# A change to a kernel

A Trainium2 kernel in raw Bass. Each change is traced through the code before it is run; then its result is given, and at the end why.

## The inputs

From the reference program:

~~~python
D_MODEL = 1024
BATCH = 1
SEQ = 512
DEPTH = 2
DEC_BATCH = 1
DEC_SEQ = 64
PAST_LEN = 256
CHUNK = 64
Q_BLOCK = 128
N_EVEN = (DEPTH + 1) // 2
N_ODD = DEPTH // 2
DEEP_ALPHA = (2.0 * DEPTH) ** 0.25
DEEP_BETA = (8.0 * DEPTH) ** -0.25
EPS = 1e-6
D_FF = 2816
GDN_H = 4
GDN_DK = 128
GDN_DV = 128
GDN_CONV = 4
GDN_QKV = GDN_H * (2 * GDN_DK + GDN_DV)
MLA_H = 4
MLA_NOPE = 128
MLA_ROPE = 64
MLA_V = 128
MLA_Q_LORA = 256
MLA_KV_LORA = 128
MLA_SCALE = (MLA_NOPE + MLA_ROPE) ** -0.5
ROPE_THETA = 10000.0
OFF_Z = GDN_QKV
OFF_B = OFF_Z + GDN_H * GDN_DV
OFF_A = OFF_B + GDN_H
OFF_QA = OFF_A + GDN_H
OFF_KVA = OFF_QA + MLA_Q_LORA
IN_COLS = OFF_KVA + MLA_KV_LORA + MLA_ROPE
MIX_OUT = GDN_H * GDN_DV + MLA_H * MLA_V
S5_M = 16
S5_G = D_MODEL // S5_M
S5_P = 64
kernel_name = 'hybrid_streaming_gdn_mla_s5'
~~~

The reference program's inputs, by name, type and shape:

~~~text
x_prompt: float32 [1, 512, 1024]
x_sample: float32 [1, 64, 1024]
c_prompt: float32 [1, 1024]
c_sample: float32 [1, 1024]
cache_mla_latent: float32 [1, 1, 256, 128]
cache_mla_krope: float32 [1, 1, 256, 64]
state_gdn: float32 [1, 1, 4, 128, 128]
state_gdn_conv: float32 [1, 1, 3, 1536]
state_s5_re: float32 [1, 1, 64, 64]
state_s5_im: float32 [1, 1, 64, 64]
w_ada: float32 [2, 1024, 9216]
b_ada: float32 [2, 9216]
ln_g: float32 [2, 3, 1024]
ln_b: float32 [2, 3, 1024]
w_ff_in: float32 [2, 2, 1024, 5632]
w_ff_out: float32 [2, 2, 2816, 1024]
w_mix_in: float32 [1, 1024, 2504]
gdn_conv_w: float32 [1, 4, 1536]
gdn_a_log: float32 [1, 4]
gdn_dt_bias: float32 [1, 4]
gdn_norm_w: float32 [1, 128]
mla_q_norm: float32 [1, 256]
mla_w_q_b: float32 [1, 256, 768]
mla_kv_norm: float32 [1, 128]
mla_w_kv_b: float32 [1, 128, 1024]
w_mix_out: float32 [1, 1024, 1024]
s5_lambda_re: float32 [1, 64, 64]
s5_lambda_im: float32 [1, 64, 64]
s5_log_dt: float32 [1, 64]
s5_b_re: float32 [1, 64, 64, 16]
s5_b_im: float32 [1, 64, 64, 16]
s5_c_re: float32 [1, 64, 16, 64]
s5_c_im: float32 [1, 64, 16, 64]
s5_d: float32 [1, 1024]
s5_w_glu: float32 [1, 1024, 1024]
s5_w_out: float32 [1, 1024, 1024]
~~~

## The kernel

This version passes the check below. Parts that the changes do not touch are left out, as marked.

~~~python
from contextlib import ExitStack
import numpy as np
import concourse.bass as bass
from concourse import mybir
F32 = mybir.dt.float32
F32R = mybir.dt.float32r
ALU = mybir.AluOpType
ACT = mybir.ActivationFunctionType
AX = mybir.AxisListType
P = 128
D = 1024
KD = D // P
SEQ, DEC = 512, 64
TOKENS = SEQ + DEC
HALF = TOKENS // 2
# ... lines 16 to 18 left out
ALPHA = (2.0 * 2) ** 0.25
EPS = 1e-6
# ... lines 21 to 24 left out
SQ = 4
# ... lines 26 to 41 left out
MLA_SCALE = float((128 + 64) ** -0.5)
C_EPS = 0
# ... lines 44 to 49 left out
C_RNS = C_ALOG + 1
C_RNB = C_RNS + 1
C_OEPS = C_RNB + 1
C_HPI = C_OEPS + 1
C_LNS = C_HPI + 1
C_LNB = C_LNS + 1
NCOLS = C_LNB + 1
# ... lines 57 to 69 left out
class Chain:
    def __init__(self, eng, sem):
        self.eng, self.sem, self.n = eng, sem, 0
    def step(self, ins):
        self.n += 1
        ins.then_inc(self.sem, 1)
        self.eng.wait_ge(self.sem, self.n)
def trunk(nc, i, o):
    stack = ExitStack()
    sem = lambda name: stack.enter_context(nc.semaphore(name))
# ... lines 80 to 106 left out
    ident = re("ident", [P, P])
    mean_w = re("mean_w", [P, P])
# ... lines 109 to 116 left out
    cols = re("cols", [P, NCOLS])
# ... lines 118 to 120 left out
    c_act = rt("c_act", [P, 2, D])
    ada_w = rt("ada_w", [P, 2, 2, D])
    ada_out = rt("ada_out", [P, 2, D])
    uf = nc.alloc_sbuf_tensor_at("uf", [P, KD, TOKENS], F32, offset=A0)
    u_f32 = nc.alloc_sbuf_tensor_at("u_f32", [P, KD, TOKENS], F32, offset=U0 + KD * TOKENS * 4)
    def ln_scratch(n, at):
        hi = A0 + at * TOKENS * 4
        lo = hi + HS * TOKENS * 4
        return (nc.alloc_sbuf_tensor_at(f"sq{n}", [P, SQ, HALF], F32, offset=hi),
                nc.alloc_sbuf_tensor_at(f"ln_std{n}", [P, 2, HALF], F32, offset=lo),
                nc.alloc_sbuf_tensor_at(f"ln_rstd{n}", [P, 2, HALF], F32, offset=lo + TOKENS * 4))
    ln_tail = ln_scratch("_tail", SEGS[1][1])
    ln_front = (nc.alloc_sbuf_tensor_at("sq_front", [P, SQ, HALF], F32, offset=A0),
                nc.alloc_sbuf_tensor_at("ln_std_front", [P, 2, HALF], F32, offset=A0 + 2 * TOKENS * 4),
                nc.alloc_sbuf_tensor_at("ln_rstd_front", [P, 2, HALF], F32, offset=A0 + 3 * TOKENS * 4))
    def ln_tiles(n):
        return ln_front if n == 4 else ln_tail
# ... lines 138 to 142 left out
    ada_w1 = nc.alloc_sbuf_tensor_at("ada_w1", [P, KD, D], F32, offset=A0)
    ps = nc.alloc_psum_tensor("ps", [P, 8, 512], F32)
    def pair(n, width=HALF):
        return ps[:, 2 * n:2 * n + 2, 0:width]
    s_in = sem("conditioning_loaded")
    s_in2 = sem("conditioning_loaded_again")
    s_cst = sem("constants_loaded")
    s_w0 = [sem(f"first_modulation_weights_{n}") for n in range(4)]
    s_w1 = [sem(f"second_modulation_weights_{n}") for n in range(4)]
    s_ada_w = [sem(f"modulation_weights_{n}") for n in range(2)]
    s_ada_c = sem("conditioning_ready")
    s_late = sem("late_constants_loaded")
    s_ada_t = sem("modulation_tile_summed")
    s_mod0 = sem("first_modulation_row_summed")
    s_mod1 = sem("second_modulation_row_summed")
    s_raw = [sem(f"weight_block_loaded_{n}") for n in range(NS)]
    s_whi = sem("weight_hi_ready")
    s_wlo = sem("weight_lo_ready")
    s_blk = sem("block_product_done")
    s_bh = sem("first_half_product_done")
    s_ra = sem("first_half_residual_ready")
    s_evac = sem("block_banks_free")
    s_sg = sem("silu_ready")
    s_hh = sem("hidden_hi_ready")
    s_hl = sem("hidden_ready")
    s_ts = sem("ln_tile_sum_ready")
    s_mean = sem("ln_mean_ready")
    s_cen = sem("ln_centred")
# ... lines 171 to 176 stand in the diff
    s_sv = sem("u_scales_ready")
    s_uhi = sem("u_hi_ready")
    s_up = sem("u_ready")
    s_x = sem("x_ready")
    s_dve = sem("vector_step")
    s_act = sem("scalar_step")
    s_out = sem("outputs_stored")
    first = {}
    n = 0
    for name, count in STREAM:
        first[name] = n
        n += count
    n_blocks = n
    done = lambda name: first[name] + dict(STREAM)[name]
    WIDTH = []
    for name, count in STREAM:
        w_ = (SEGS[int(name[-1])][1] * P if name[:3] == "out" else KD * P if name in ("mix_out", "s5_out") else BLOCK)
        WIDTH += [1536, 1024] if name == "mla" else [w_] * count
    def stream_load(sp, name, src):
        for b in range(dict(STREAM)[name]):
            g = first[name] + b
            if g >= NS:
                sp.wait_ge(s_blk, g - NS + 1)
            sp.dma_start(w_raw[:, g % NS, 0:WIDTH[g]], src(b)).then_inc(s_raw[g % NS], 16)
    def split_hi(act, g):
# ... lines 202 to 205 left out
    def split_lo(dve, g):
        if g >= n_blocks:
            return
        dve.wait_ge(s_raw[g % NS], 16 * (g // NS + 1))
        dve.wait_ge(s_whi, g + 1)
        dve.tensor_tensor(w_lo[:, g % NS, 0:WIDTH[g]], w_raw[:, g % NS, 0:WIDTH[g]],
                          w_hi[:, g % NS, 0:WIDTH[g]].bitcast(F32), ALU.subtract).then_inc(s_wlo, 1)
# ... lines 213 to 223 left out
    def weights(g, tiles, kk):
        return [w[:, g % NS, 0:kk * tiles * P].rearrange("p (k m c) -> p k m c", k=kk, m=tiles) for w in (w_hi, w_lo)]
    def keep_warm(pe, bank_, count):
        w = w_hi[:, first["mla"] % NS, :]
# ... lines 228 to 231 left out
    def product(pe, name, b, tiles, kk, mov_hi, mov_lo, ready=None):
        g, hi, lo = first[name] + b, tile_of(mov_hi), tile_of(mov_lo)
        wh, wl = weights(g, tiles, kk)
        pe.wait_ge(s_wlo, g + 1)
        if g >= 2:
            pe.wait_ge(s_evac, g - 1)
        for m_ in range(tiles):
            for k in range(kk):
                if ready is not None and m_ == 0:
                    ready(k)
                mm = three(pe, pair(2 * (b % 2) + m_), wh[:, k, m_, :], wl[:, k, m_, :],
                           halves(hi(k)), halves(lo(k)), k == 0, k == kk - 1)
        mm.then_inc(s_blk, 1)
    def half_step(pe, g, b, tiles, kk, hi, lo, a, k):
        wh, wl = weights(g, tiles, kk)
        for m_ in range(tiles):
            mm = three_half(pe, pair(2 * (b % 2) + m_)[:, a, :], wh[:, k, m_, :], wl[:, k, m_, :],
                            halves(hi(k))[:, a, :], halves(lo(k))[:, a, :], k == 0, k == kk - 1)
        return mm
    def head(pe, name, n):
        g, hi, lo = first[name], tile_of(u_hi), tile_of(u_lo)
        pe.wait_ge(s_wlo, g + 1)
        if n:
            pe.wait_ge(s_ra, 2 * n)
        for k in range(KD):
            wait_u_half(pe, n, 0, k)
            half_step(pe, g, 0, 2, KD, hi, lo, 0, k)
            if n and k == 1:
                late_mean(pe, n - 1, 1)
        if n:
# ... lines 262 to 267 stand in the diff
                if b == 0:
                    wait_u_half(pe, n, 1, k)
                mm = half_step(pe, g + b, b, 2, KD, hi, lo, 1, k)
            mm.then_inc(s_blk, 1)
    def tail(pe, name, n, kk, mov_hi, mov_lo):
        g, hi, lo = first[name] + KD - 2, tile_of(mov_hi), tile_of(mov_lo)
        for b in range(2):
            pe.wait_ge(s_wlo, g + b + 1)
            pe.wait_ge(s_evac, g + b - 1)
            if b:
                mean_of_sum(pe, n, 1)
            for k in range(kk):
                mm = half_step(pe, g + b, b, 1, kk, hi, lo, 0, k)
            mm.then_inc(s_bh, 1)
        mean_of_sum(pe, n, 0)
        for k in range(kk):
            if k == 4:
                late_mean(pe, n, 0)
            if k == 5:
                square_sums(pe, n, 0)
# ... lines 288 to 293 stand in the diff
        for b in range(KD - 2):
            product(pe, name, b, 1, kk, mov_hi, mov_lo, ready if b == 0 else None)
        tail(pe, name, n, kk, mov_hi, mov_lo)
    def ffn_sync(sp, f):
        for s, (j0, n) in enumerate(SEGS):
            win, wout = i["w_in"][f], i[f"w_out{s}"][f]
            stream_load(sp, f"in{f}{s}", lambda b: win[j0 + b, :, :])
            stream_load(sp, f"out{f}{s}", lambda b: wout[b, :, :])
    def ffn_tensor(pe, f):
        n_ln = (0, 2, 3, 5)[f]
        for s, (j0, n) in enumerate(SEGS):
            name = f"in{f}{s}"
            if s == 0:
                head(pe, name, n_ln)
            for b in range(0 if s else 2, n):
                product(pe, name, b, 2, KD, u_hi, u_lo)
            h0 = FT * f + j0
            hidden = lambda k: pe.wait_ge(s_hl, h0 + (n - 2 if k == 0 else n)) if k in (0, n - 2) else None
            if s == 0:
                for b in range(KD):
                    product(pe, f"out{f}{s}", b, 1, n, h_hi, h_lo, hidden if b == 0 else None)
            else:
                out_tensor(pe, f"out{f}{s}", n_ln, n, h_hi, h_lo, hidden)
    def ffn_scalar(act, f):
        for s, (j0, n) in enumerate(SEGS):
            g0 = first[f"in{f}{s}"]
            for b in range(n):
                split_hi(act, g0 + b + 2)
                act.wait_ge(s_blk, g0 + b + 1)
                act.activation(halves(sg[:, b % 2, :]), pair(2 * (b % 2)), ACT.Silu).then_inc(s_sg, 1)
            g1 = first[f"out{f}{s}"]
# ... lines 325 to 330 left out
    def ffn_vector(dve, f):
        site = (0, 2, 3, 5)[f]
        stages = s5_parameter_stages_vector(dve) if f == 2 else {}
        for s, (j0, n) in enumerate(SEGS):
            g0, h0 = first[f"in{f}{s}"], FT * f + j0
            for b in range(n):
                split_lo(dve, g0 + b + 2)
                dve.wait_ge(s_sg, h0 + b + 1)
                dve.tensor_tensor(halves(hf[:, b % 2, :]), pair(2 * (b % 2) + 1), halves(sg[:, b % 2, :]),
# ... lines 340 to 350 left out
            if s == 0:
                gate_vector(dve, site)
                for b in range(KD):
                    split_lo(dve, first[f"out{f}0"] + b + 2)
# ... lines 355 to 360 left out
    def residual_part(dve, site, b, lo, hi, st):
        a = lo // HALF
        return dve.scalar_tensor_tensor(out=x[:, b, lo:hi], in0=pair(2 * (b % 2))[:, a, lo - a * HALF:hi - a * HALF],
                                        scalar=res_gate[:, site, b, st:st + 1], in1=x[:, b, lo:hi], op0=ALU.mult,
                                        op1=ALU.add)
    def residual(dve, name, site, b):
        dve.wait_ge(s_blk, first[name] + b + 1)
        residual_part(dve, site, b, 0, HALF, 0)
        residual_second_half(dve, site, b)
    def residual_second_half(dve, site, b):
        residual_part(dve, site, b, HALF, SEQ, 0)
        residual_part(dve, site, b, SEQ, TOKENS, 1).then_inc(s_evac, 1)
    def out_vector(dve, name, n, stages={}):
        g1 = first[name]
        for b in range(KD - 2):
            split_lo(dve, g1 + b + 2)
            residual(dve, name, n, b)
            if b in stages:
                stages[b]()
        ln_vector(dve, name, n)
    def half(t, k, a):
        return t[:, k, a * HALF:a * HALF + HALF]
    SUM_STEPS = KD - 2
    def mean_of_sum(pe, n, a):
        pe.wait_ge(s_ts, SUM_STEPS * n + (SUM_STEPS if a == 0 else SUM_STEPS - 1))
        pe.matmul(pair(1)[:, a, :], mean_w[:, :], tile_sum(n)[:, a * HALF:a * HALF + HALF], start=True, stop=False)
    def mean_tile(pe, k, a):
        return pe.matmul(pair(1)[:, a, :], mean_w[:, :], half(x, k, a), start=False, stop=k == KD - 1)
    def late_mean(pe, n, a):
        if a == 0:
            pe.wait_ge(s_ra, 2 * n + 2)
        else:
            pe.wait_ge(s_evac, done(LN_NAMES[n]))
        for k in range(KD - 1 if a == 0 else KD - 2, KD):
            m = mean_tile(pe, k, a)
        m.then_inc(s_mean, 1)
    def square_sums(pe, n, a):
# ... lines 398 to 405 stand in the diff
        g_next = done(name)
        sq, ln_std, _ = ln_tiles(n)
        for a in range(2):
            split_hi(act, g_next + a)
            for k in range(KD):
                act.wait_ge(s_cen, ln_count(n, a, k))
                if a or k >= SQ:
# ... lines 413 to 419 stand in the diff
            for k in range(KD):
                act.wait_ge(s_nrm, ln_count(n, a, k))
                act.activation(half(x, k, a), half(x, k, a), ACT.Identity, scale=ln_g[:, n, k:k + 1],
                               bias=ln_b[:, n, k:k + 1]).then_inc(s_x, 1)
    def u_full(n):
        return uf if n == 4 else u_f32
    def u_scalar(act, n, a, between={}):
        act.wait_ge(s_sv, n + 1)
        if n == 4:
            act.wait_ge(s_blk, done("out21"))
        lo, hi = (0, HALF) if a == 0 else (HALF, SEQ)
        for k in range(KD):
            if k in between:
                between[k]()
            if n:
                act.wait_ge(s_nrm, ln_count(n - 1, a, k))
            act.activation(u_full(n)[:, k, lo:hi], x[:, k, lo:hi], ACT.Identity, scale=u_scale[:, n, k, 0:1],
                           bias=u_shift[:, n, k, 0:1]).then_inc(s_uf, 1)
            if n != 4:
                wait_modulated(act, n, a, k)
                act.activation(half(u_hi, k, a), half(u_f32, k, a), ACT.Copy).then_inc(s_uhi, 1)
    def u_sample(dve, n, k):
        if n:
            dve.wait_ge(s_nrm, ln_count(n - 1, 1, k))
        dve.tensor_scalar(span(u_full(n)[:, k, :], 1), span(x[:, k, :], 1), u_scale[:, n, k, 1:2],
                          u_shift[:, n, k, 1:2], ALU.mult, ALU.add).then_inc(s_us, 1)
# ... lines 446 to 450 left out
    def u_gpsimd(pool, n):
        for a in range(2):
            for k in range(KD):
                pool.wait_ge(s_uhi, ln_count(nth(n), a, k))
                pool.tensor_tensor(half(u_lo, k, a), half(u_f32, k, a), half(u_hi, k, a).bitcast(F32),
                                   ALU.subtract).then_inc(s_up, 1)
    def sum_gpsimd(pool, n):
        for b in range(1, KD - 2):
            pool.wait_ge(s_evac, first[LN_NAMES[n]] + b + 1)
            if b >= 2:
                pool.wait_ge(s_ts, SUM_STEPS * n + b - 1)
            pool.tensor_tensor(tile_sum(n)[:, :], x[:, 0, :] if b == 1 else tile_sum(n)[:, :], x[:, b, :],
                               ALU.add).then_inc(s_ts, 1)
        pool.wait_ge(s_ra, 2 * n + 1)
        pool.wait_ge(s_ts, SUM_STEPS * n + SUM_STEPS - 1)
        pool.tensor_tensor(tile_sum(n)[:, 0:HALF], tile_sum(n)[:, 0:HALF], half(x, KD - 2, 0),
                           ALU.add).then_inc(s_ts, 1)
    def wait_u_half(eng, n, a, k):
        eng.wait_ge(s_up, ln_count(nth(n), a, k))
    def wait_u(eng, n):
        wait_u_half(eng, n, 1, KD - 1)
    def ln_vector(dve, name, n):
        g_next = done(name)
        ln_std, ln_rstd = ln_tiles(n)[1:]
        if n < NMOD - 1:
            scale_vector(dve, n + 1)
        dve.wait_ge(s_bh, 2 * n + 1)
        residual_part(dve, n, KD - 2, 0, HALF, 0).then_inc(s_ra, 1)
        split_lo(dve, g_next)
        dve.wait_ge(s_bh, 2 * n + 2)
        residual_part(dve, n, KD - 1, 0, HALF, 0).then_inc(s_ra, 1)
        for a in range(2):
            if a:
                for b in range(KD - 2, KD):
                    dve.wait_ge(s_blk, first[name] + b + 1)
                    residual_second_half(dve, n, b)
            dve.wait_ge(s_mean, 2 * n + a + 1)
            for k in range(KD):
                dve.tensor_tensor(half(x, k, a), half(x, k, a), pair(1)[:, a, :], ALU.subtract).then_inc(s_cen, 1)
# ... lines 490 to 500 stand in the diff
            return
        u_sample(dve, n + 1, KD - 1)
        wait_modulated(dve, n + 1)
        dve.wait_ge(s_nrm, ln_count(n, 1, KD - 1))
        for k in range(KD):
            dve.tensor_scalar(x[:, k, :], x[:, k, :], ln_g[:, n, k:k + 1], ln_b[:, n, k:k + 1],
                              ALU.mult, ALU.add).then_inc(s_x, 1)
        dve.wait_ge(s_x, KD * (n + 1))
    def ada_product(dve, w, t, st, n):
        flat = mod[:, :, :, :].rearrange("p c k b -> p (c k) b")
        ts = slice(t, t + 1) if isinstance(t, int) else bass.ds(t, 1)
        return dve.scalar_tensor_tensor(out=ada_out[:, n % 2, :], in0=w, scalar=1.0, in1=c_act[:, st, :],
                                        op0=ALU.mult, op1=ALU.mult,
                                        accum_out=flat[:, ts, st:st + 1].rearrange("p a b -> p (a b)"))
    def ada_sync(sp):
        sp.dma_start(c_col[:, :, :], i["c_col"]).then_inc(s_in, 16)
        sp.dma_start(c_act[:, :, :], i["c"]).then_inc(s_in, 16)
        for j in range(4):
            sp.dma_start(ada_w0[:, 2 * j:2 * j + 2, :, :],
                         i["w_ada0"][:, 2 * j:2 * j + 2, :, :]).then_inc(s_w0[j], 16)
            sp.dma_start(ada_w1[:, 2 * j:2 * j + 2, :], i["w_ada"][:, 2 * j:2 * j + 2, :]).then_inc(s_w1[j], 16)
    def conditioning_scalar(act, loaded, again):
        act.wait_ge(loaded, 16 if again else 32)
        if not again:
            act.activation(c_col[:, :, :], c_col[:, :, :], ACT.Silu)
# ... lines 526 to 556 left out
    def with_bias(dve, c, src):
        bias = b_ada[:, c, :].rearrange("p (k b) -> p k b", b=1).broadcast_to([P, KD, 2])
        return dve.tensor_tensor(mod[:, c, :, :], src, bias, ALU.add)
# ... lines 560 to 573 left out
    def gate_vector(dve, n):
        dve.wait_ge(s_ada_t, 2 * KD * (3 * n + 1))
        chains["dve"].step(with_bias(dve, 3 * n + 2, mod[:, 3 * n + 2, :, :]))
        w = 1.0 if n % 3 == 1 else 0.5
        chains["dve"].step(dve.tensor_scalar(res_gate[:, n, :, :], mod[:, 3 * n + 2, :, :], 1.0, w / ALPHA,
                                             ALU.add, ALU.mult))
    def scale_vector(dve, n):
        link = chains["dve"].step
        shift, scale = mod[:, 3 * n, :, :], mod[:, 3 * n + 1, :, :]
# ... lines 583 to 585 left out
        link(with_bias(dve, 3 * n + 1, scale))
        if n == 0:
            dve.tensor_scalar(u_scale[:, 0, :, :], scale, 1.0, None, ALU.add)
# ... lines 589 to 591 left out
        g = ln_g[:, n - 1, :].rearrange("p (k b) -> p k b", b=1).broadcast_to([P, KD, 2])
        b = ln_b[:, n - 1, :].rearrange("p (k b) -> p k b", b=1).broadcast_to([P, KD, 2])
        link(dve.tensor_scalar(scale, scale, 1.0, None, ALU.add))
        dve.tensor_tensor(u_scale[:, n, :, :], scale, g, ALU.mult)
        link(dve.tensor_tensor(u_shift[:, n, :, :], scale, b, ALU.mult))
# ... lines 597 to 635 left out
    M_SLOT = (first["mla"] + 1) % NS
    assert WIDTH[first["mla"] + 1] * 4 + 2 * BYTES <= BLOCK * 4
# ... lines 638 to 640 left out
    ru3.at = U0 + HEADS * TOKENS * 4
    sqo = ru3("sqo", [P, HEADS, TOKENS])
    ru3.at = U0 + 14 * TOKENS * 4
# ... lines 644 to 655 left out
    rt3.at = PP0
# ... lines 657 to 700 left out
    g_in = first["mix_in"]
    g_mla = first["mla"]
# ... lines 703 to 706 left out
    def mix_gpsimd(pool):
# ... lines 708 to 713 left out
        pool.wait_ge(s_blk, g_mla)
# ... lines 715 to 722 left out
    def late_pair(ti):
        return pair(ti % 2)
    def wait_late_tile(eng, ti):
        if ti % 2 == 0:
            eng.wait_ge(s_ld, ti // 2 + 1)
        else:
            eng.wait_ge(s_blk, g_in + LATE + ti // 2 + 1)
    def mix_in_tensor(pe):
# ... lines 731 to 734 left out
        for ti in range(LATE_TILES):
# ... lines 736 to 746 left out
            mm.then_inc(s_blk if m_ else s_ld, 1)
# ... lines 748 to 758 left out
    def mix_in_scalar(act):
        def evacuate(src, t):
            act.activation(xp[:, t:t + 1, 3:3 + HALF], src[:, 0:1, :], ACT.Copy)
            act.activation(xp[:, t:t + 1, 3 + HALF:3 + SEQ], src[:, 1:2, 0:SEQ - HALF], ACT.Copy)
            return act.activation(xp[:, t:t + 1, SEQ + 6:PADW], src[:, 1:2, SEQ - HALF:HALF], ACT.Copy)
# ... lines 764 to 768 left out
        for b in range(LATE):
            split_hi(act, g_in + b + 2)
            act.wait_ge(s_blk, g_in + b + 1)
            if b == 0:
                wait_u(act, 1)
            for m_ in range(2):
                last = evacuate(pair(2 * (b % 2) + m_), 2 * b + m_)
# ... lines 776 to 810 left out
    def mix_in_vector(dve):
# ... lines 812 to 816 left out
        def conv(t):
            if t >= 2:
                dve.wait_ge(s_qkv, t - 1)
            for a in range(CONV):
                wcol = cols[:, C_CONV + 4 * t + a:C_CONV + 4 * t + a + 1]
                if a:
                    dve.wait_ge(s_conv, 4 * t + a)
                    ins = dve.scalar_tensor_tensor(out=ctmp[:, t % 2, 0:W], in0=xp[:, t, a:a + W],
# ... lines 825 to 829 left out
        for b in range(LATE):
            split_lo(dve, g_in + b + 2)
# ... lines 832 to 834 left out
        for b in range(LATE, 6):
            split_lo(dve, g_in + b + 2)
# ... lines 837 to 840 left out
        split_lo(dve, g_in + 8)
        norm_start(dve)
        norm_inverse(dve, 0)
        split_lo(dve, g_in + 9)
        for j in range(4):
            norm_apply(dve, j)
        split_lo(dve, g_in + 10)
# ... lines 848 to 852 left out
        split_lo(dve, g_in + 11)
# ... lines 854 to 872 left out
    def norm_sum(pe, n_):
        pe.wait_ge(s_nsq, n_ + 1)
        j = n_ if n_ < 8 else (0, 0, 1)[n_ - 8]
        for a in range(2):
            m = pe.matmul(pair(2)[0:16, a, :], onecol[:, 15 - j:31 - j], halves(norm_buffer(n_))[:, a, :],
                          start=n_ in (0, 8), stop=n_ in (7, 10))
        m.then_inc(s_nss, 1)
    def norm_std(act, part):
        if part == 0:
            act.wait_ge(s_nss, 8)
            act.activation(halves(rn[0:8, :]), pair(2)[0:8], ACT.Sqrt, bias=cols[0:8, C_RNB:C_RNB + 1],
                           scale=cols[0:8, C_RNS:C_RNS + 1]).then_inc(s_nst, 1)
        else:
            act.wait_ge(s_nss, 11)
            act.activation(halves(rn[32:34, :]), pair(2)[0:2], ACT.Sqrt, bias=cols[0:2, C_LNB:C_LNB + 1],
                           scale=cols[0:2, C_LNS:C_LNS + 1]).then_inc(s_nst, 1)
    def norm_inverse(dve, part):
        dve.wait_ge(s_nst, part + 1)
        r = rn[0:8, :] if part == 0 else rn[32:34, :]
        dve.reciprocal(r, r).then_inc(s_rn, 1)
    SPREAD_PAIR = (2, 3, 2, 3, 2, 3, 3, 2, 3, 2)
    SPREAD_FREE = (0, 0, 1, 2, 3, 4, 6, 5, 7, 8)
    def norm_spread(pe, j):
# ... lines 896 to 901 left out
        for a in range(2):
            m = pe.matmul(pair(SPREAD_PAIR[j])[:, a, :], ident[r, c:c + 1].broadcast_to([r.stop - r.start, P]),
                          halves(rn[r, :])[:, a, :], start=True, stop=True)
        m.then_inc(s_rb, 1)
    def norm_apply(dve, j):
        dve.wait_ge(s_rb, j + 1)
        spread = pair(SPREAD_PAIR[j])
        if j < 8:
            ins = dve.tensor_tensor(halves(qkv[:, j, :]), halves(qkv[:, j, :]), spread, ALU.mult)
        elif j == 8:
            for m_ in range(2):
                ins = dve.scalar_tensor_tensor(out=halves(qa[:, m_, :]), in0=halves(qa[:, m_, :]),
                                               scalar=cols[:, C_QN + m_:C_QN + m_ + 1], in1=spread,
                                               op0=ALU.mult, op1=ALU.mult)
        else:
            ins = dve.scalar_tensor_tensor(out=halves(ckv[:, 0:TOKENS]), in0=halves(kvraw[:, :]),
                                           scalar=cols[:, C_KVN:C_KVN + 1], in1=spread,
                                           op0=ALU.mult, op1=ALU.mult)
        ins.then_inc(s_ru, 1)
    def gates_first(act):
        step = lambda ins, n_: (ins.then_inc(s_ga, 1), act.wait_ge(s_ga, n_))
        act.wait_ge(s_gv, 1)
        step(act.activation(rows[0:4, :], misc[64:68, :], ACT.Sigmoid), 1)
        step(act.activation(t1[0:4, :], misc[96:100, :], ACT.Identity, bias=cols[96:100, C_DT:C_DT + 1]), 2)
        step(act.activation(t2[0:4, :], t1[0:4, :], ACT.Abs), 3)
    def gates_softplus(act):
        step = lambda ins, n_: (ins.then_inc(s_ga, 1), act.wait_ge(s_ga, n_))
        step(act.activation(t2[0:4, :], t2[0:4, :], ACT.Exp, scale=-1.0), 4)
        step(act.activation(t2[0:4, :], t2[0:4, :], ACT.Ln, bias=1.0), 5)
        step(act.activation(cols[0:4, C_ALOG:C_ALOG + 1], cols[0:4, C_ALOG:C_ALOG + 1], ACT.Exp), 6)
    def gates_second(act):
        step = lambda ins, n_: (ins.then_inc(s_ga, 1), act.wait_ge(s_ga, n_))
        act.wait_ge(s_gv, 5)
        step(act.activation(rows[32:36, :], gcum[0:4, :], ACT.Copy), 7)
        step(act.activation(t3[0:4, :], gcum[0:4, :], ACT.Exp), 8)
        step(act.activation(rows[96:100, :], t1[0:4, :], ACT.Exp), 9)
# ... lines 938 to 944 left out
    def gates_decay(dve):
# ... lines 946 to 949 left out
        chains["dve"].step(dve.tensor_scalar(t1[0:4, :], t1[0:4, :], cols[0:4, C_ALOG:C_ALOG + 1], -1.0, ALU.mult,
# ... lines 951 to 954 left out
        dve.tensor_tensor(t1[0:4, :].rearrange("p (c t) -> p c t", t=CH),
                          g3[:, :, CH - 1:CH].broadcast_to([4, 9, CH]), g3, ALU.subtract).then_inc(s_gv, 1)
# ... lines 957 to 965 left out
    def norms_tensor(pe):
# ... lines 967 to 969 left out
        for b, t0, n_ in BLK:
            m = pe.transpose(ps[0:n_, b // 4, (b % 4) * P:(b % 4) * P + P], rows[:, t0:t0 + n_], ident[:, :])
        m.then_inc(s_ct, 1)
    def bank(n_, rows_=P, width=P):
# ... lines 974 to 983 left out
    def gdn_tensor(pe):
        def gram(b, t0, n_):
# ... lines 986 to 993 left out
            for h in range(HEADS):
                m = pe.matmul(bank(0, P, n_)[:, h, :], ident[0:4, h:h + 1].broadcast_to([4, P]),
# ... lines 996 to 1007 left out
            for i_, f in ((3, k), (4, v)):
                for h in range(HEADS):
                    m = pe.transpose(bank(i_, n_)[:, h, :], f(h), ident[:, :])
                m.then_inc(s_g1[w], 1)
            keep_warm(pe, 7, 6)
        def first_product(b, n_, lv):
# ... lines 1014 to 1020 left out
            for h in range(HEADS):
                m = pe.matmul(bank(level_banks(w)[0], n_, n_)[:, h, :], cm[0:n_, h, 0:n_],
                              zi[0:n_, h, 0:n_] if lv else ident[0:n_, 0:n_], start=True, stop=True)
# ... lines 1024 to 1076 left out
    def gdn_scalar(act):
        def keyed(b, n_):
# ... lines 1079 to 1084 left out
            for h in range(HEADS):
                act.activation(kp[0:n_, h, :], bank(3, n_)[:, h, :], ACT.Copy, scale=col(2, h))
            for h in range(HEADS):
                act.activation(kd[0:n_, 4 * b + h, :], bank(3, n_)[:, h, :], ACT.Copy, scale=col(3, h))
            act.wait_ge(s_g1[w], 5 * j + 5)
            for h in range(HEADS):
                ins = act.activation(vp[0:n_, h, :], bank(4, n_)[:, h, :], ACT.Copy, scale=col(0, h))
            ins.then_inc(s_kv[w], 1)
        act.wait_ge(s_col, 1)
        for j_, blocks in enumerate(PAIRS_OF_BLOCKS):
            for b, t0, n_ in blocks:
# ... lines 1096 to 1098 left out
                act.activation(dl[0:n_, :, 0:n_], dl[0:n_, :, 0:n_], ACT.Exp, scale=-1.0).then_inc(s_de[w], 1)
# ... lines 1100 to 1121 left out
    def gdn_vector(dve):
        link = chains["dve"].step
        mask = lambda m_, n_: masks[0:n_, m_:m_ + 1, 0:n_].broadcast_to([n_, HEADS, n_])
        def scaled(b, t0, n_):
# ... lines 1126 to 1141 left out
            for h in range(HEADS):
                ins = dve.scalar_tensor_tensor(out=dl[0:n_, h, 0:n_], in0=bank(1, n_, n_)[:, h, :], scalar=col(0, h),
# ... lines 1144 to 1159 left out
        def start(b, n_):
# ... lines 1161 to 1163 left out
            one = ident[0:n_, 0:n_].rearrange("p (a c) -> p a c", a=1).broadcast_to([n_, HEADS, n_])
# ... lines 1165 to 1185 left out
        dve.wait_ge(s_blk, g_mla)
# ... lines 1187 to 1245 left out
    def chunk_next_state(dve, c):
# ... lines 1247 to 1250 left out
        for h in range(HEADS):
            ins = dve.scalar_tensor_tensor(out=st[:, s, h, :], in0=st[:, s, h, :], scalar=ge[:, h, c:c + 1],
# ... lines 1253 to 1292 left out
    def onorm_std(act):
        act.wait_ge(s_nss, 15)
        act.activation(halves(ostd[0:4, :]), pair(2)[0:4], ACT.Sqrt, bias=cols[0:4, C_OEPS:C_OEPS + 1],
                       scale=1.0 / P).then_inc(s_nst, 1)
# ... lines 1297 to 1302 left out
    def onorm_sums(pe):
        pe.wait_ge(s_oc, 9)
        for h in range(HEADS):
            pe.wait_ge(s_nsq, 11 + h + 1)
            for a in range(2):
                m = pe.matmul(pair(2)[0:16, a, :], onecol[:, 15 - h:31 - h], halves(sqo[:, h, :])[:, a, :],
                              start=h == 0, stop=h == 3)
            m.then_inc(s_nss, 1)
    def onorm_spread(pe):
        pe.wait_ge(s_rn, 3)
        for h in range(HEADS):
# ... lines 1314 to 1317 left out
            for a in range(2):
                m = pe.matmul(pair(GATED_PAIR[h])[:, a, :], ident[0:4, h:h + 1].broadcast_to([4, P]),
                              halves(oinv[0:4, :])[:, a, :], start=True, stop=True)
            m.then_inc(s_rb, 1)
    def onorm_vector(dve):
        dve.wait_ge(s_zs, 1)
        for h in range(HEADS):
            dve.wait_ge(s_nsq, 11 + h + 1)
            dve.scalar_tensor_tensor(out=og[:, h, :], in0=og[:, h, :], scalar=cols[:, C_NORMW:C_NORMW + 1],
                                     in1=zg[:, h, :], op0=ALU.mult, op1=ALU.mult).then_inc(s_zs, 1)
        dve.wait_ge(s_nst, 3)
        dve.reciprocal(oinv[0:4, :], ostd[0:4, :]).then_inc(s_rn, 1)
# ... lines 1330 to 1333 left out
        for h in range(HEADS):
            dve.wait_ge(s_rb, 10 + h + 1)
            dve.wait_ge(s_zs, h + 2)
            dve.tensor_tensor(halves(og[:, h, :]), halves(og[:, h, :]), pair(GATED_PAIR[h]), ALU.mult).then_inc(s_ru, 1)
# ... lines 1338 to 1369 left out
    def mla_tensor(pe):
# ... lines 1371 to 1373 left out
        for m_ in range(6):
# ... lines 1375 to 1379 left out
            for k in range(2):
                mm = three(pe, pair(QUERY_PAIR[m_]), wq[0][:, k, m_, :], wq[1][:, k, m_, :],
                           halves(cq_hi[:, k, :]), halves(cq_lo[:, k, :]), k == 0, k == 1)
            mm.then_inc(s_mp if m_ < 5 else s_blk, 1)
# ... lines 1384 to 1388 left out
        for h in range(HEADS):
            pe.wait_ge(s_ru, 10 + h + 1)
            mm = three(pe, pair(GATED_PAIR[h], KPAD // 2), wkv[0][:, h * P:h * P + P], wkv[1][:, h * P:h * P + P],
                       kh[0], kh[1], True, True)
            mm.then_inc(s_mp, 1)
        for t in range(7):
# ... lines 1395 to 1398 left out
            mm.then_inc(s_mp if t < 6 else s_blk, 1)
        pe.wait_ge(s_evac, g_mla + 2)
        pe.wait_ge(s_late, 32)
        for n_, (w, src) in enumerate(((swap[:, 0, :], qr[:, 0, :]), (swap[:, 0, :], qr[:, 1, :]),
                                       (swap[0:64, 1, :], misc[0:64, :]), (swap[0:64, 2, :], misc[0:64, :]))):
            for a in range(2):
                mm = pe.matmul(pair(n_)[:, a, :], w, halves(src)[:, a, :], start=True, stop=True)
# ... lines 1406 to 1409 left out
        for n in range(NU + 3):
# ... lines 1411 to 1421 left out
            if 2 <= n < NU + 2:
# ... lines 1423 to 1427 left out
                for t in range(-(-nk // P)):
                    w = min(P, nk - t * P)
                    mm = pe.transpose(ps[0:w, 2 + u % 2, t * P:t * P + nq], pp[0:nq, u % 3, t * P:t * P + w],
                                      ident[0:nq, 0:nq])
# ... lines 1432 to 1443 left out
    def mla_scalar(act):
        for m_ in range(6):
            act.wait_ge(s_mp if m_ < 5 else s_blk, m_ + 1 if m_ < 5 else g_mla + 1)
            dst = qn[:, m_, :] if m_ < 4 else qr[:, m_ - 4, :]
            act.activation(halves(dst), pair(QUERY_PAIR[m_]), ACT.Copy).then_inc(s_me if m_ < 5 else s_evac, 1)
# ... lines 1449 to 1452 left out
        for h in range(HEADS):
            act.wait_ge(s_mp, 6 + h)
            act.activation(kn[:, h, :].rearrange("p (a t) -> p a t", a=2), pair(GATED_PAIR[h], KPAD // 2),
                           ACT.Copy).then_inc(s_me, 1)
        act.wait_ge(s_ol, 4)
        for t in range(7):
            act.wait_ge(s_mp if t < 6 else s_blk, 10 + t if t < 6 else g_mla + 2)
            act.activation(vt[:, t, :], ps[:, VALUE_BANK[t], :], ACT.Copy).then_inc(s_me if t < 6 else s_evac, 1)
        split_hi(act, g_mla + 3)
        for n in range(NU + 3):
            if n < NU:
# ... lines 1464 to 1467 left out
                act.activation(pp[0:nq, n % 3, 0:nk], score(n, nq, 0, nk), ACT.Exp, bias=sm[0:nq, 1, n:n + 1],
                               scale=MLA_SCALE, accum_out=sm[0:nq, 2, n:n + 1]).then_inc(s_sx, 1)
# ... lines 1470 to 1488 left out
    def mla_vector(dve):
        link = chains["dve"].step
        split_lo(dve, g_mla + 2)
        split_lo(dve, g_mla + 3)
        dve.wait_ge(s_rope, 32)
        for j in range(2):
            dve.wait_ge(s_rp, j + 1)
            link(dve.tensor_tensor(halves(rtmp[:, :]), pair(j), halves(rope[:, 1, :]), ALU.mult))
# ... lines 1497 to 1500 left out
        link(dve.tensor_tensor(halves(kr[:, 0:TOKENS]), pair(2), halves(rope[:, 0, :]), ALU.mult))
        link(dve.tensor_tensor(halves(rtmp[:, :]), pair(3), halves(rope[:, 1, :]), ALU.mult))
        dve.tensor_tensor(kr[:, 0:TOKENS], kr[:, 0:TOKENS], rtmp[:, :], ALU.add).then_inc(s_kr, 1)
        for n in range(NU + 3):
# ... lines 1505 to 1512 left out
            if 1 <= n <= NU:
# ... lines 1514 to 1516 left out
                link(dve.reciprocal(sm[0:nq, 3, u:u + 1], sm[0:nq, 2, u:u + 1]))
# ... lines 1518 to 1533 left out
    def out_scalar(act, name, n):
        for b in range(KD - 2):
            split_hi(act, first[name] + b + 2)
# ... lines 1537 to 1561 left out
    S_SLOT = (first["glu"] + 2) % NS
# ... lines 1563 to 1637 left out
    def s5_sync(sp):
        glu = lambda b: i["w_glu"][b, :, :]
        g0 = first["glu"]
        for b in range(4):
# ... lines 1642 to 1646 left out
            sp.wait_ge(s_blk, g - NS + 1)
# ... lines 1648 to 1663 left out
    C2 = float(2 * np.pi - C1)
    BIG = 12582912.0
    CLIP = 3.1415925
    def turns(eng, link, a, r):
        link(eng.tensor_scalar(r, a, float(1 / (2 * np.pi)), BIG, ALU.mult, ALU.add))
# ... lines 1669 to 1675 left out
    def power_row(a, w):
        return steps[:, a:a + w].rearrange("p (q j) -> p q j", q=1).broadcast_to([P, PAIRS, w])
# ... lines 1678 to 1703 left out
    def s5_parameter_stages_vector(dve):
        link = chains["s5"].step
# ... lines 1706 to 1711 left out
        def one_frame():
# ... lines 1713 to 1720 left out
            link(tt(p3(ang, W), one(th).broadcast_to([P, PAIRS, W]), power_row(0, W), ALU.mult))
            link(tt(pw[:, 0, :, :], one(lrdt).broadcast_to([P, PAIRS, W]), power_row(0, W), ALU.mult))
# ... lines 1723 to 1731 left out
        def input_matrix():
# ... lines 1733 to 1736 left out
            link(dve.reciprocal(den, den))
# ... lines 1738 to 1746 left out
            crb, cib = (one(v).broadcast_to([P, PAIRS, 16]) for v in (cr, ci))
# ... lines 1748 to 1754 left out
        def last_states():
# ... lines 1756 to 1764 left out
            link(dve.tensor_reduce(sc[:, 3, 0:16], ident[:, :].rearrange("p (g m) -> p m g", g=8), AX.X, ALU.add))
            tt(d_diag[:, :, :], sc[:, 3, 0:16].rearrange("p (k m) -> p k m", k=1).broadcast_to([P, KD, 16]),
               d_skip[:, :].rearrange("p (k m) -> p k m", m=1).broadcast_to([P, KD, 16]), ALU.mult)
        def outer(n, w, m, first_op, second_op, d, ready):
            q = slice(4 * n, 4 * n + 4)
            pr, pi = (pw[:, z, q, 0:w].rearrange("p q (j b) -> p q j b", b=1).broadcast_to([P, 4, w, 16])
                      for z in range(2))
            mr, mi = (m[:, z, q, :].rearrange("p q (b c) -> p q b c", b=1).broadcast_to([P, 4, w, 16])
# ... lines 1773 to 1790 left out
        def turning_angles():
            dve.memset(bp[:, :, :, :], 0.0).then_inc(s_pv5, 1)
            link(tt(rot[:, 1, :, :], one(theta).broadcast_to([P, PAIRS, NC]), power_row(17, NC), ALU.mult))
# ... lines 1794 to 1798 left out
        def decay():
            link(dve.tensor_copy(rho[:, :, :], one(radius).broadcast_to([P, PAIRS, NC])))
# ... lines 1801 to 1809 left out
    def s5_parameter_stages_scalar(act):
        step = lambda ins, n_: (ins.then_inc(s_pa, 1), act.wait_ge(s_pa, n_))
        def time_step():
            act.wait_ge(s_ada_t, 4 * ADA_UNITS)
            act.wait_ge(s_par, 16 * 5)
            step(act.activation(sc[:, 0, :], par[:, 2, :], ACT.Exp), 1)
        def powers():
# ... lines 1817 to 1820 left out
            step(act.activation(pw[:, 1, :, :], a3, ACT.Sin), 2)
            step(act.activation(r3, a3, ACT.Abs), 3)
            step(act.activation(r3, r3, ACT.Sin, scale=-1.0, bias=cols[:, C_HPI:C_HPI + 1]), 4)
# ... lines 1824 to 1829 left out
        def frame():
            act.wait_ge(s_pv5, 3)
            step(act.activation(rot[:, 0, :, :], rot[:, 1, :, :], ACT.Abs), 5)
            act.activation(rot[:, 1, :, :], rot[:, 1, :, :], ACT.Sin)
            step(act.activation(rot[:, 0, :, :], rot[:, 0, :, :], ACT.Sin, scale=-1.0,
                                bias=cols[:, C_HPI:C_HPI + 1]), 6)
        return {"out20": {1: time_step, 2: powers}, "out21": {1: input_pairs, 5: frame}}
    def s5_vector(dve):
        link = chains["s5"].step
# ... lines 1839 to 1880 left out
        g0 = first["glu"]
        for b in range(4):
# ... lines 1883 to 1892 left out
            split_lo(dve, g0 + b + 2)
# ... lines 1894 to 1930 left out
    def s5_scalar(act):
# ... lines 1932 to 1968 left out
        g0 = first["glu"]
        for b in range(4):
            act.wait_ge(s_blk, g0 + b + 1)
            for m_ in range(2):
                if b >= 1:
                    act.wait_ge(s_gl, 2 * b + m_ - 1)
                ins = act.activation(halves(sg[:, m_, :]), pair(2 * (b % 2) + m_), ACT.Sigmoid)
# ... lines 1976 to 1979 left out
    def s5_tensor(pe):
        def end_matrix_turn(n):
# ... lines 1982 to 1984 left out
            for z in range(2):
                for q in range(4):
                    m = pe.transpose(ps[:, 2 + z, q * P:q * P + P], be[:, n % 2, z, q, :], ident[:, :])
            m.then_inc(s_et, 1)
        def lags(n):
            pe.wait_ge(s_wl[n % 3], 16 * (n // 3 + 1))
            for q in range(4):
# ... lines 1992 to 1994 left out
                pe.matmul(out[:, 0:16], ident[:, 32 * q:32 * q + 32], d_diag[:, n, :], start=False, stop=False)
                m = pe.matmul(out, bp[:, 1, 4 * n + q, :], powers_of[1], start=False, stop=True)
            m.then_inc(s_h5, 1)
        def frames_turn(n):
# ... lines 1999 to 2001 left out
            for j in range(SUB):
                m = pe.transpose(ps[0:NC, j // 4, (j % 4) * P:(j % 4) * P + P],
                                 uf[:, n, :].rearrange("p (c s) -> p s c", s=SUB)[:, SUB - 1 - j, :], ident[:, :])
            m.then_inc(s_t3, 1)
        def regroup(n):
            pe.wait_ge(s_u3, n + 1)
            for g in range(8):
                m = pe.transpose(ps[:, g // 4, (g % 4) * NC:(g % 4) * NC + NC], u3[0:NC, n % 2, g, :],
                                 ident[0:NC, 0:NC])
# ... lines 2011 to 2041 left out
        def output_turn(u):
# ... lines 2043 to 2045 left out
            for s in range(SUB):
                m = pe.transpose(ps[:, 6 + s // 4, (s % 4) * NC:(s % 4) * NC + NC], y3[0:NC, u % 2, s, :],
                                 ident[0:NC, 0:NC])
            m.then_inc(s_y5, 1)
        pe.wait_ge(s_evac, first["glu"])
# ... lines 2051 to 2075 left out
    constant_loads = [(ident[:, :], i["ident"]), (mean_w[:, :], i["mean_w"]), (onecol[:, :], i["onecol"]),
                      (b_ada[:, :, :], i["b_ada"]), (ln_g[:, :, :], i["ln_g"]), (ln_b[:, :, :], i["ln_b"]),
                      (cols[:, :], i["cols"])]
    chains = {}
# ... lines 2080 to 2090 left out
    def _(pool):
# ... lines 2092 to 2114 left out
        for a in range(2):
            for k in range(KD):
                pool.wait_ge(s_x, KD * (NMOD - 1) + KD * a + k + 1)
                pool.dma_start(half(o["y"], k, a), half(x, k, a)).then_inc(s_out, 16)
        pool.wait_ge(s_out, 16 * (2 * KD + STORES))
    @block.scalar
    def _(act):
        chains["act"] = Chain(act, s_act)
# ... lines 2123 to 2133 left out
        ffn_scalar(act, 2)
        s5_scalar(act)
        ffn_scalar(act, 3)
    @block.vector
    def _(dve):
        chains["dve"] = Chain(dve, s_dve)
        chains["s5"] = Chain(dve, s_s5v)
        ada_vector_first(dve)
        scale_vector(dve, 0)
        for b in range(2):
            split_lo(dve, b)
        for k in range(KD):
            u_sample(dve, 0, k)
        ffn_vector(dve, 0)
        mix_vector(dve)
        dve.wait_ge(s_ada_c, 2)
        ffn_vector(dve, 1)
        ffn_vector(dve, 2)
        s5_vector(dve)
        ffn_vector(dve, 3)
    @block.tensor
    def _(pe):
        ada_tensor_first(pe)
        ffn_tensor(pe, 0)
        mix_tensor(pe)
        ffn_tensor(pe, 1)
# ... lines 2160 to 2169 stand in the diff
    z = lambda c: np.zeros((D, c), np.float32)
    w = np.concatenate([w[:, 0:1536], w[:, 2312:2440], w[:, 2440:2504], w[:, 2048:2052], z(28), w[:, 2052:2056], z(28),
                        w[:, 2056:2312], w[:, 1536:2048]], axis=1)
    a["w_mix_in"] = tiles(w, 2, KD)
    qb = n["mla_w_q_b"][0].reshape(256, HEADS, 192)
    qb = np.concatenate([qb[:, :, 0:128].reshape(256, 512), qb[:, :, 128:].reshape(256, 256)], axis=1)
    a["w_q_b"] = tiles(qb, 6, 2)[0]
    kb = n["mla_w_kv_b"][0].reshape(128, HEADS, 256)
    a["w_kv_b"] = np.ascontiguousarray(np.concatenate([kb[:, :, 0:128].reshape(128, 512),
                                                       kb[:, :, 128:].reshape(128, 512)], axis=1))
    a["w_mix_out"] = tiles(n["w_mix_out"][0], 1, KD)
    a["conv_state"] = np.ascontiguousarray(n["state_gdn_conv"][0, 0].reshape(3, QT, P).transpose(2, 1, 0))
    a["gdn_state"] = np.ascontiguousarray(n["state_gdn"][0, 0].transpose(1, 0, 2))
    a["cache_latent"] = np.ascontiguousarray(n["cache_mla_latent"][0, 0].T)
    kt = n["cache_mla_krope"][0, 0].T
    a["cache_rope"] = np.concatenate([kt, kt])
    for k, src, per in (("w_glu", "s5_w_glu", 2), ("w_s5_out", "s5_w_out", 1)):
        a[k] = tiles(n[src][0], per, KD)
    two = lambda v: v.reshape(PAIRS, P, *v.shape[2:]).swapaxes(0, 1)
    a["s5_par"] = np.stack([two(v) for v in (n["s5_lambda_re"][0], n["s5_lambda_im"][0],
                                             np.repeat(n["s5_log_dt"][0][:, None], 64, axis=1),
                                             n["state_s5_re"][0, 0], n["state_s5_im"][0, 0])], axis=1)
    a["s5_b"] = np.stack([two(n["s5_b_re"][0]), two(n["s5_b_im"][0])], axis=1)
# ... lines 2193 to 2199 stand in the diff
    cols[:, C_KVN] = n["mla_kv_norm"][0]
    cols[96:100, C_DT] = n["gdn_dt_bias"][0]
    cols[0:4, C_ALOG] = n["gdn_a_log"][0]
    cols[0:8, C_RNS] = [128.0] * 4 + [1.0] * 4
    cols[0:8, C_RNB] = [128.0 * EPS] * 4 + [EPS] * 4
    cols[0:2, C_LNS] = [1.0 / 256, 1.0 / 128]
    cols[0:2, C_LNB] = EPS
    cols[:, C_OEPS] = EPS
    cols[:, C_HPI] = np.pi / 2
    a["cols"] = cols
def returned(r):
    y = r["y"].transpose(1, 0, 2).reshape(D, TOKENS).T
    conv = {s: r["conv_" + s].transpose(2, 1, 0).reshape(1, 1, 3, QT * P) for s in "ps"}
    gdn = {s: r["gdn_" + s].transpose(1, 0, 2)[None, None] for s in "ps"}
    lat, kr = r["latent"].T, r["krope"].T
    s5 = {s: [r["s5_" + s][:, z, :].T.reshape(1, 1, 64, 64) for z in range(2)] for s in "ps"}
    return (y[None, :SEQ], y[None, SEQ:], lat[None, None, :SEQ], kr[None, None, :SEQ], gdn["p"], conv["p"],
            *s5["p"], lat[None, None, SEQ:], kr[None, None, SEQ:], gdn["s"], conv["s"], *s5["s"])
def shape_constants():
    from numpy import arange, eye, float32, zeros
    t, s = arange(P)[:, None], arange(P)[None, :]
    masks = zeros((P, 7, P), float32)
    for lv in range(6):
        b = 1 << lv
        masks[:, lv, :] = (t // (2 * b) == s // (2 * b)) & (t // b % 2 == 1) & (s // b % 2 == 0)
    masks[:, 6, :] = (t // CH == s // CH) & (t <= s)
# ... lines 2226 to 2231 left out
    half = 32
    inv = (np.float32(10000.0) ** (-arange(half, dtype=float32) / float32(half))).astype(float32)
# ... lines 2234 to 2243 left out
    return {"steps": steps, "ident": eye(P, dtype=float32), "mean_w": np.full((P, P), 1.0 / D, float32), "masks": masks,
            "swap": swap, "onecol": onecol, "rope": rope, "blockdiag": bd.reshape(P, P)}
def kernel(**inputs):
# ... lines 2247 to 2252 left out
    def tiles(w, per, kk):
        nb = w.shape[1] // (per * P)
        w = w.reshape(kk, P, nb, per, P).transpose(2, 1, 0, 3, 4)
        return np.ascontiguousarray(w.reshape(nb, P, kk * per * P))
# ... lines 2257 to 2260 left out
    a["w_ada0"] = np.ascontiguousarray(n["w_ada"][0, :, 0:D].reshape(KD, P, KD, P).transpose(1, 2, 0, 3))
    wa = n["w_ada"].transpose(0, 2, 1).reshape(18 * KD, P, D)[KD:]
# ... lines 2263 to 2280 left out
~~~

## The check

Each version is built for the chip and then run in the instruction-level simulator with its race detector on. The run must end, and the outputs must be finite and agree with the reference within bounds. A version can fail by a data race, a semaphore race, a deadlock, NaN or inf, wrong values, a read of memory that it has not written, or a refusal by the build. The simulator fills memory that was never written with NaN and refuses most reads of bytes that still belong to an earlier tile.

## Change 1, to the kernel above

~~~diff
--- before.py
+++ after.py
@@ -171,6 +171,8 @@
     s_sq = sem("ln_square_ready")
     s_var = sem("ln_square_summed")
     s_std = sem("ln_std_ready")
+    s_ri = sem("ln_reciprocal_ready")
+    s_rs = sem("ln_reciprocal_spread")
     s_nrm = sem("ln_normed")
     s_uf = sem("u_prompt_modulated")
     s_us = sem("u_sample_modulated")
@@ -262,6 +264,8 @@
             square_sums(pe, n - 1, 1)
         pe.wait_ge(s_wlo, g + 2)
         for k in range(KD):
+            if n and k == 3:
+                rstd_spread(pe, n - 1, 1)
             half_step(pe, g + 1, 1, 2, KD, hi, lo, 0, k)
         for b in range(2):
             for k in range(KD):
@@ -288,6 +292,8 @@
             mm = half_step(pe, g, 0, 1, kk, hi, lo, 1, k)
         mm.then_inc(s_blk, 1)
         for k in range(kk):
+            if k == 10 - kk:
+                rstd_spread(pe, n, 0)
             mm = half_step(pe, g + 1, 1, 1, kk, hi, lo, 1, k)
         mm.then_inc(s_blk, 1)
     def out_tensor(pe, name, n, kk, mov_hi, mov_lo, ready=None):
@@ -398,8 +404,22 @@
         sq = ln_tiles(n)[0]
         for k in range(KD):
             pe.wait_ge(s_sq, ln_count(n, a, k))
-            pe.matmul(pair(3)[:, a, :], mean_w[:, :], sq[:, k % SQ, :], start=k == 0,
-                      stop=k == KD - 1).then_inc(s_var, 1)
+            for j in range(QUADS):
+                m = pe.matmul(quad_sums(a)[32 * j:32 * j + 32, :], mean_w[:, 32 * j:32 * j + 32],
+                              sq[:, k % SQ, QW * j:QW * j + QW], start=k == 0, stop=k == KD - 1)
+            m.then_inc(s_var, 1)
+    QUADS, QW = 4, HALF // 4
+    def quad_sums(a):
+        return pair(3)[:, a, 0:QW]
+    def spread_rstd(a):
+        return pair(3, 512)[:, a, P:P + HALF]
+    def rstd_spread(pe, n, a):
+        rstd = ln_tiles(n)[2]
+        pe.wait_ge(s_ri, 2 * n + a + 1)
+        for j in range(QUADS):
+            m = pe.matmul(spread_rstd(a)[:, QW * j:QW * j + QW], mean_w[32 * j:32 * j + 1, :],
+                          rstd[32 * j:32 * j + 1, a, 0:QW], start=True, stop=True)
+        m.then_inc(s_rs, 1)
     LN_NAMES = ("out01", "mix_out", "out11", "out21", "s5_out", "out31")
     ln_count = lambda n, a, k: 2 * KD * n + KD * a + k + 1
     def ln_scalar(act, name, n):
@@ -413,7 +433,8 @@
                     act.wait_ge(s_var, ln_count(n, a, k) - SQ)
                 act.activation(sq[:, k % SQ, :], half(x, k, a), ACT.Square).then_inc(s_sq, 1)
             act.wait_ge(s_var, ln_count(n, a, KD - 1))
-            act.activation(ln_std[:, a, :], pair(3)[:, a, :], ACT.Sqrt, bias=cols[:, C_EPS:C_EPS + 1]).then_inc(s_std, 1)
+            act.activation(ln_std[:, a, 0:QW], quad_sums(a), ACT.Sqrt, bias=cols[:, C_EPS:C_EPS + 1],
+                           scale=float(D) ** -2).then_inc(s_std, 1)
             if n < NMOD - 1:
                 u_scalar(act, n + 1, a, s5_first_turn_scalar(act) if n == 3 and a else {})
                 continue
@@ -490,11 +511,12 @@
             if a:
                 split_lo(dve, g_next + 1)
             dve.wait_ge(s_std, 2 * n + a + 1)
-            chains["dve"].step(dve.reciprocal(ln_rstd[:, a, :], ln_std[:, a, :]))
+            dve.reciprocal(ln_rstd[:, a, 0:QW], ln_std[:, a, 0:QW]).then_inc(s_ri, 1)
             dve.wait_ge(s_sq, ln_count(n, a, KD - 1))
             dve.wait_ge(s_cen, ln_count(n, a, KD - 1))
+            dve.wait_ge(s_rs, 2 * n + a + 1)
             for k in range(KD):
-                dve.tensor_tensor(half(x, k, a), half(x, k, a), ln_rstd[:, a, :], ALU.mult).then_inc(s_nrm, 1)
+                dve.tensor_tensor(half(x, k, a), half(x, k, a), spread_rstd(a), ALU.mult).then_inc(s_nrm, 1)
                 if a and n < NMOD - 1 and k:
                     u_sample(dve, n + 1, k - 1)
         if n == NMOD - 1:
@@ -2160,10 +2182,12 @@
         ffn_tensor(pe, 2)
         late_mean(pe, 3, 1)
         square_sums(pe, 3, 1)
+        rstd_spread(pe, 3, 1)
         s5_tensor(pe)
         ffn_tensor(pe, 3)
         late_mean(pe, 5, 1)
         square_sums(pe, 5, 1)
+        rstd_spread(pe, 5, 1)
     stack.close()
 def mixer_layout(a, n, tiles):
     w = n["w_mix_in"][0]
@@ -2193,7 +2217,7 @@
     a["s5_c"] = np.stack([two(n[k][0].swapaxes(1, 2)) for k in ("s5_c_re", "s5_c_im")], axis=1)
     a["s5_d"] = np.ascontiguousarray(n["s5_d"][0].reshape(KD, P).T)
     cols = np.zeros((P, NCOLS), np.float32)
-    cols[:, C_EPS] = EPS / ALPHA ** 2
+    cols[:, C_EPS] = EPS / ALPHA ** 2 / D ** 2
     cols[:, C_CONV:C_CONV + 48] = n["gdn_conv_w"][0].reshape(CONV, QT, P).transpose(2, 1, 0).reshape(P, 48)
     cols[:, C_NORMW] = n["gdn_norm_w"][0]
     cols[:, C_QN:C_QN + 2] = n["mla_q_norm"][0].reshape(2, P).T
~~~

### Trace

1. Hunks in diff order.
   - Semaphores `s_ri` and `s_rs` are added.
   - `head` calls `rstd_spread(pe, n - 1, 1)` at k == 3 of the `g + 1` half-0 loop.
   - `tail` calls `rstd_spread(pe, n, 0)` at `k == 10 - kk`.
   - `square_sums` splits each matmul into four of M=32, N=72, on bank 6+a. `quad_sums`, `spread_rstd` and `rstd_spread` are new.
   - ScalarE's Sqrt shrinks to [128, 72] with `scale=float(D) ** -2`.
   - VectorE's reciprocal shrinks and raises `s_ri` in place of a chain step. The multiply waits on `s_rs` and reads PSUM columns 128..415 of bank 6+a.
   - Two explicit spreads follow `square_sums` for n = 3 and 5.
   - `C_EPS` is divided by D².

2. Is the arithmetic right? `mean_w` is filled with 1/D, so `quad_sums` holds var. Sqrt gives sqrt(var/D² + eps/(ALPHA²·D²)) = std/D, and the reciprocal is D/std. The spread matmul has K=1 with weights `mean_w[32j:32j+1, :]` = 1/D, giving 1/std. 1/D is 2^-10, so both scalings are exact. The bias is about 5e-13, a normal fp32. The C_EPS column has one printed user, the Sqrt. The values agree with the former ones.

3. Shapes. HALF = 288, QW = 72. For j = 0, output partitions 0..31 hold tokens 0..71; for j = 3, partitions 96..127 hold tokens 216..287. Sqrt reads [128, 72], all written by the four quadrants. `rstd[32j:32j+1, a, 0:72]` is inside what the reciprocal wrote. The spread writes columns 128 + 72j .. 199 + 72j, the last ending at 415, inside 512. The multiply reads exactly 128..415, so nothing unwritten is read.

4. Do the interleaved groups spoil each other's accumulation? For k = 0 all four j start, and for k = 1..7 they add. In the Trainium skill's PSUM page a start clears bits over the bank times the quadrants written, and groups in different quadrants of one bank are independent. Each j owns one quadrant. The spread's starts clear the whole bank's bits, but `s_ri` comes after `s_std`, so the sums are closed and read by then.

5. Operand legality. Stationary [128, 32] to output partition 32j is column tile 32j; K=1 operands begin at partition 32j, and starts 0/32/64/96 are stated as tile positions. `ln_rstd` is F32 from the same allocator as `sq`, which is already multiplied by `mean_w`. VectorE takes one PSUM input and one SBUF input. All are legal.

6. Row tiles: the four spread matmuls sit on row groups 0, 32, 64, 96 and write one bank in all quadrants, back to back. Can they collide? On silicon, writes from different row tiles into one bank × quadrant may overlap and raise a collision. The columns are disjoint and all four are on one engine's queue, with MATMULs starting and completing in program order. No byte is shared, so an address-based race check has no conflicting pair. Whether the check models concurrent row tiles is not shown. This remains an open risk.

7. Does `k == 10 - kk` ever hold? For mix_out and s5_out kk appears to be KD = 8 (`WIDTH` gives KD * P), so k = 2. For the FFN kk = `SEGS[1][1]`, whose value is left out. D_FF gives 22 tiles. In `ln_scratch`, `sq` takes SQ·HALF = 1152 columns = 2 tiles between tile `SEGS[1][1]` and HS + `SEGS[1][1]`, while the first segment's hidden tiles number more than the second's. A 12 + 10 split leaves exactly the two tiles, hence k = 0. A 13 + 9 split would give k = 1. The call fires on either.

8. Deadlock at the half-0 spread. PE waits `s_ri` ≥ 2n+1 before `s_blk` of the last block. The reciprocal needs Sqrt; Sqrt needs `s_var` from `square_sums(pe, n, 0)` at k == 5 of the previous block's loop, already issued. After `scale_vector`, VectorE's a = 0 path has waited only on `s_bh`, `s_mean`, `split_lo(g_next)` and `s_std`. ScalarE's `split_hi(act, g_next)` precedes the squares the old code already needed there. `u_scalar` for n = 4 waits `done("out21")`, but only after Sqrt. No cycle results.

9. Half-1 spread in `head`. PE waits `s_wlo` ≥ g+2 first; VectorE issues `split_lo(dve, g_next + 1)` before waiting `s_std`, so both pass. `late_mean` and `square_sums` for half 1 precede in `head`. Counts: n = 0 uses 1 and 2, n = 3 uses 7 and 8, n = 5 uses 11 and 12, on both semaphores, each with a single incrementing engine in order. Every LN gets its half-1 spread: n = 0, 1, 2, 4 through the next `head`, n = 3 and 5 explicitly. The mix_in call to `head` is left out; the half-1 `late_mean` for n = 0 has no other printed site.

10. Banks now stay busy longer: bank 6+a was free after Sqrt and is now read by VectorE until `s_nrm`. Half 0: after the spread PE writes bank 5, then in `head` banks 0, 2, 3 and 7. Bank 6 is written only by `half_step(pe, g + 1, 1, ...)`, after `wait_u_half(pe, n, 0, k)` for all eight k, which descends from `s_up`, `s_uhi` and `s_nrm`. Half 1: bank 7 is next written by b = 1 of the last loop, after b = 0 waited half 1 for every k. Both are ordered.

11. After n = 3, `s5_tensor` follows. The printed writes go to banks 2, 3 (`end_matrix_turn`) and 0, 1 (`frames_turn`, `regroup`); `output_turn` uses 6 and 7 but depends on `y3`. The bank of `lags` and the opening sequence are left out, so an early write of bank 7 against VectorE's read cannot be settled. After n = 5 no matmul follows.

12. SBUF reuse. The reciprocal's removed chain step ordered the multiply behind it; now `s_ri`, PE, then `s_rs` do so. PE's read of `ln_rstd` ends before `s_rs`, which VectorE waits on before `s_nrm`, so later hidden tiles or another reciprocal over those bytes follow it. The `sq` slot is reused after `s_var`, raised by the j = 3 matmul, which completes after j = 0..2.

13. Weighing. No certain fault appears. The riskiest new access is VectorE's long read of bank 6+a, closed on the printed paths by `wait_u_half`. What remains is the same-bank row-tile writes and the unseen opening of `s5_tensor`, both of which would surface as a bank conflict. The forecast is a pass.

Verdict before the run: it passes the check (chance of passing: 69 in 100).

### Result

The version failed with a data race.

~~~text
PsumBankConflict: PSUM bank conflict (core 0): PE WRITE(ps) and the earlier PE WRITE(ps) both use PSUM bank 6, partitions 0-31, and nothing orders them: the earlier instruction is PE instruction #3238 and engine PE is only synchronized with PE instructions through #3222. PSUM collision: two Tensor Engine matmuls from different row tiles (stationary operands at SBUF partitions 0 and 32, tiling mode 32x128) write the same PSUM bank quadrant (partitions 0-127 and 0-127) without ordering. The PE array runs different row tiles of one tiling mode concurrently; on trn2 this is NRT error 1004 (PSUM_COLLISION) at 4 or more fp32 columns per matmul and silently wrong sums at 1-2 columns.
Prior Instruction I-10482 :  PE Matmult wait:S[ln_reciprocal_ready]>=1 out=[dt.float32@ps_set+3200:[[4096, 128], [1, 72]]] in=[dt.float32@ln_rstd_tail_80_set:[[576, 1], [1, 72]], dt.float32@mean_w_58_set:[[128, 1], [1, 128]]] start_tensor_calc=True stop_tensor_calc=True tile_size=(32, 128) tile_position=(0, 0) 
Current Instruction I-10483 :  PE Matmult out=[dt.float32@ps_set+3272:[[4096, 128], [1, 72]]] in=[dt.float32@ln_rstd_tail_80_set+18432:[[576, 1], [1, 72]], dt.float32@mean_w_58_set+4096:[[128, 1], [1, 128]]] start_tensor_calc=True stop_tensor_calc=True tile_size=(32, 128) tile_position=(32, 0) 
~~~

## Trying a fix

Step 6 named this risk: I-10482 and I-10483 are the j = 0 and j = 1 matmuls of `rstd_spread`, at row tiles 0 and 32, both in bank 6. Disjoint columns do not help. A repair must make each matmul await its predecessor's completion.

~~~diff
--- before.py
+++ after.py
@@ -418,7 +418,8 @@
         pe.wait_ge(s_ri, 2 * n + a + 1)
         for j in range(QUADS):
-            m = pe.matmul(spread_rstd(a)[:, QW * j:QW * j + QW], mean_w[32 * j:32 * j + 1, :],
-                          rstd[32 * j:32 * j + 1, a, 0:QW], start=True, stop=True)
-        m.then_inc(s_rs, 1)
+            if j:
+                pe.wait_ge(s_rs, QUADS * (2 * n + a) + j)
+            pe.matmul(spread_rstd(a)[:, QW * j:QW * j + QW], mean_w[32 * j:32 * j + 1, :],
+                      rstd[32 * j:32 * j + 1, a, 0:QW], start=True, stop=True).then_inc(s_rs, 1)
     LN_NAMES = ("out01", "mix_out", "out11", "out21", "s5_out", "out31")
     ln_count = lambda n, a, k: 2 * KD * n + KD * a + k + 1
@@ -515,5 +516,5 @@
             dve.wait_ge(s_sq, ln_count(n, a, KD - 1))
             dve.wait_ge(s_cen, ln_count(n, a, KD - 1))
-            dve.wait_ge(s_rs, 2 * n + a + 1)
+            dve.wait_ge(s_rs, QUADS * (2 * n + a + 1))
             for k in range(KD):
                 dve.tensor_tensor(half(x, k, a), half(x, k, a), spread_rstd(a), ALU.mult).then_inc(s_nrm, 1)
~~~

Each later row tile now starts only after the preceding one has completed, so no two of them are open in one bank. `s_rs` rises by four per half, to 48 at the end, and VectorE waits for all four. The next half's first increment follows `s_ri`, hence VectorE's previous wait. The main remaining risk is the left-out opening of `s5_tensor`, which could write bank 7 during VectorE's reads. A pass is more likely than not. Chance of passing: 76 in 100.

The patched version passed the check.

The run confirms that the three waits cure the collision without a new report, and VectorE's larger count matches the four increments that `s_rs` now gets per half; the patched version was not run on a chip. The four spread matmuls give up their overlap, while the rest of the change stays. "A repair must make each matmul await its predecessor's completion" is too strong: separate banks, or operands on one row tile, would also avoid the collision. The remark on `s5_tensor` rests on left-out lines.

## Why change 1 failed

The start partition of a K=1 operand picks its row tile, and one engine's queue does not keep row tiles apart. The Trainium skill's PSUM page leaves it to software to order writes of different row tiles to one bank and quadrant, whatever their columns. Before the change VectorE multiplied by `ln_rstd` straight from SBUF, so there was no spread; the square sums used all 128 rows, one row tile.

The fault is real on trn2: at 72 fp32 columns per matmul that page gives error 1004.

The trace in hindsight. Step 6 found the exact place, stated that different row tiles writing one bank × quadrant "may overlap and raise a collision", and then argued against it: "No byte is shared, so an address-based race check has no conflicting pair." That holds only for a checker that goes by address, which the step itself said was not shown. It also leaned on "MATMULs starting and completing in program order", which does not keep row tiles apart. The four starts 0/32/64/96, the shared `spread_rstd(a)` bank and the single wait before the loop were all printed. Step 13 then ranked VectorE's read of the bank as the riskiest new access, called this only a remaining risk and forecast a pass.

Step 5 is right that each operand is legal, but legality says nothing of order between the four matmuls. Step 10 holds for the later writes of bank 6 + a on the printed paths, but it did not count the writes inside the spread itself. The other risk named in step 13, the opening of `s5_tensor`, is untouched by the patch, and the patched version met no report there.

To carry over. When matmuls use fewer than 128 rows and their operands start at different row-tile partitions, as at 32j here, treat each start as its own row tile and check that no two unordered ones of one tiling mode write the same PSUM bank and quadrant, whatever their columns.
